# A change to a kernel

A Trainium2 kernel in raw Bass. Each change is traced through the code before it is run; then its result is given, and at the end why.

## The inputs

From the reference program:

~~~python
D_MODEL = 1024
BATCH = 1
SEQ = 512
DEPTH = 2
N_MIXERS = 2
BLOCK_Q = 128
EPS = 1e-6
FOX_HEADS = 16
FOX_HEAD_DIM = D_MODEL // FOX_HEADS
FOX_IN = 3 * D_MODEL + FOX_HEADS
FORGET_BIAS_INIT = 3.0
MLA_HEADS = 16
MLA_Q_RANK = 384
MLA_KV_RANK = 256
MLA_NOPE_DIM = 64
MLA_ROPE_DIM = 32
MLA_V_DIM = 64
MLA_QK_DIM = MLA_NOPE_DIM + MLA_ROPE_DIM
MLA_IN = MLA_Q_RANK + MLA_KV_RANK + MLA_ROPE_DIM
ROPE_THETA = 10000.0
N_GROUPS = 4
EXPERTS_PER_GROUP = 4
N_EXPERTS = N_GROUPS * EXPERTS_PER_GROUP
TOP_K_IN_GROUP = 2
D_EXPERT = 256
N_FOX_LAYERS = (DEPTH + 1) // 2
N_MLA_LAYERS = DEPTH // 2
DEPTH_2 = 1
CHUNK = 64
MIX_WIDTH = D_MODEL
CONV_WIDTH = MIX_WIDTH // 2
CONV_KSIZE = 31
RW_WIDTH = MIX_WIDTH - CONV_WIDTH
RW_HEAD_DIM = 64
RW_HEADS = RW_WIDTH // RW_HEAD_DIM
LORA_W = 64
LORA_A = 64
LORA_G = 128
RW_PROJ = 3 * RW_WIDTH + LORA_W + LORA_A + LORA_G
IN_PROJ = 2 * CONV_WIDTH + RW_PROJ
PEER_HEADS = 8
PEER_NKEYS = 128
PEER_TOPK = 16
PEER_QDIM = 256
LN_EPS = 1e-5
def setup_inputs(seed=0):
    out = dict(first_inputs(seed))
    for name, value in second_inputs(seed + 1).items():
        if name != "x":
            out[name + "_2"] = value
    return out
def setup_inputs(seed=0):
    import zlib
    import numpy as np
    out = dict(_drawn_inputs(seed))
    spreads = {}
    factors = {'b_ada': 3.082,
     'mix_norm': 7.409,
     'ffn_norm': 3.352,
     'fox_q_norm': 7.809,
     'fox_k_norm': 8.0,
     'mla_q_lat_norm': 8.0,
     'mla_kv_lat_norm': 8.0,
     'mla_q_norm': 8.0,
     'mla_k_norm': 8.0,
     'moe_b_grp': 8.0,
     'moe_b_rt': 8.0,
     'cond_b_2': 5.15,
     'conv_b_2': 8.0,
     'conv_ln_g_2': 55.103,
     'conv_ln_b_2': 200.0,
     'rw_w2_2': 38.852,
     'rw_a0_2': 8.0,
     'rw_kk_2': 61.047,
     'rw_ka_2': 35.507,
     'rw_rk_2': 4.498,
     'rw_lnx_g_2': 64.0,
     'rw_lnx_b_2': 200.0,
     'ln1_b_2': 2.804,
     'ln2_b_2': 2.781}
    for name, (base, spread) in spreads.items():
        noise = np.random.default_rng([zlib.crc32(name.encode()), seed]).standard_normal(out[name].shape)
        drawn = base * np.exp(spread * noise) if base else spread * noise
        out[name] = __import__('jax').numpy.asarray(drawn.astype(out[name].dtype))
    for name, factor in factors.items():
        out[name] = (out[name] * factor).astype(out[name].dtype)
    return out
~~~

## The kernel

This version passes the check below. Parts that the changes do not touch are left out, as marked.

~~~python
import math
from contextlib import ExitStack, contextmanager
import numpy as np
import concourse.bass as bass
from concourse import mybir
F32 = mybir.dt.float32
F32R = mybir.dt.float32r
BF16 = mybir.dt.bfloat16
I32 = mybir.dt.int32
U32 = mybir.dt.uint32
ACT = mybir.ActivationFunctionType
ALU = mybir.AluOpType
# ... lines 13 to 15 left out
TILES = SEQ // P
D = 1024
KD = D // P
BANK = 512
HALF = 256
# ... lines 21 to 24 left out
HEADS = 16
FOX_DK = D // HEADS
DV = 64
Q_RANK, KV_RANK, NOPE, ROPE = 384, 256, 64, 32
# ... lines 29 to 33 left out
class Stage:
    before = None
    def __init__(self, nc, name):
        self.nc, self.name, self.ctx, self.sem_ctx, self.sems = nc, name, ExitStack(), ExitStack(), []
    def sb(self, name, shape, dtype=F32):
        return self.ctx.enter_context(self.nc.sbuf_tensor(f"{self.name}_{name}", list(shape), dtype))
    def ps(self, name, shape, dtype=F32):
        return self.ctx.enter_context(self.nc.psum_tensor(f"{self.name}_{name}", list(shape), dtype))
# ... lines 42 to 48 left out
    def block(self):
        with self.nc.Block() as block:
            if Stage.before is not None:
# ... lines 52 to 58 left out
    def __exit__(self, *error):
        if Stage.before is not None:
            Stage.before.sem_ctx.close()
        Stage.before = self
# ... lines 63 to 68 left out
        cls.before = None
# ... lines 70 to 77 left out
def constants(nc, a, g):
    with Stage(nc, "const") as s:
        loaded = s.sem("loaded")
        with s.block() as block:
            @block.sync
            def _(sp):
                sp.dma_start(g.ident[:], a["ident"]).then_inc(loaded, 16)
# ... lines 85 to 88 left out
def modulation(nc, g, name, c_dram, w_dram, b_dram):
    CH, SLOTS = HALF_ROWS * D // BANK, 3
    with Stage(nc, name) as s:
# ... lines 92 to 95 left out
        ring = s.sb("ring", [P, SLOTS, KD, BANK])
        acc = s.ps("acc", [P, SLOTS, BANK])
# ... lines 98 to 101 left out
        with s.block() as block:
# ... lines 103 to 114 left out
            def _(act):
# ... lines 116 to 118 left out
                with act.Fori(0, CH // SLOTS) as i:
                    for u in range(SLOTS):
                        act.wait_ge(summed, SLOTS * i + u + 1)
                        nc.scalar.copy(mod[:, bass.ds((SLOTS * i + u) * BANK, BANK)], acc[:, u]).then_inc(kept, 1)
# ... lines 123 to 128 left out
            def _(pe):
                pe.wait_ge(rep, 2)
                pe.wait_ge(small, 32)
                with pe.Fori(0, CH // SLOTS) as i:
                    for u in range(SLOTS):
# ... lines 134 to 137 left out
                        nc.tensor.matmul(acc[:, u], ones[:], bias[:, bass.ds((SLOTS * i + u) * BANK, BANK)],
                                         start=False, stop=True).then_inc(summed, 1)
class SideSums:
    RING = 3
    def __init__(self, nc, s, g, w_dram, room, first, count):
        self.nc, self.g, self.w_dram = nc, g, w_dram
        self.first, self.steps = first, KD * count
# ... lines 145 to 174 left out
def normed(nc, g, name, kind, gain=None, first=None, rows_dram=None, late=None, late_bias=None):
    SHIFT, SCALE, HALVES, BANKS = 0, 1, D // BANK, 4
    with Stage(nc, name) as s:
        SLOTS = 2 if rows_dram is None else TILES
# ... lines 179 to 188 left out
        if late is not None:
            sums, bias, ones = s.sb("sums", [P, HALF_ROWS, D]), s.sb("bias", [1, HALF_ROWS, D]), s.sb("ones", [P, P])
            acc = s.ps("acc", [P, BANKS, BANK])
# ... lines 192 to 194 left out
        with s.block() as block:
            @block.sync
            def _(sp):
                if late is not None:
# ... lines 199 to 201 left out
                if gain is not None:
                    sp.dma_start(gain_row[:], gain).then_inc(loaded, 16)
                if rows_dram is not None:
# ... lines 205 to 209 left out
            def _(act):
                def keep_late(n):
                    m = late_rows[n // HALVES] * HALVES + n % HALVES
                    act.wait_ge(summed, n + 1)
                    nc.scalar.copy(g.mod[:].rearrange("p j d -> p (j d)")[:, m * BANK:(m + 1) * BANK], acc[:, n % BANKS]).then_inc(mod_kept, 1)
# ... lines 215 to 220 left out
                if late is not None:
# ... lines 222 to 225 left out
                if late is not None:
# ... lines 227 to 234 left out
            def _(dve):
                then = Chain(dve, order)
                if late is not None:
# ... lines 238 to 252 left out
                if late is not None:
                    dve.wait_ge(mod_kept, HALVES)
                if gain is not None:
# ... lines 256 to 261 left out
                for t in range(TILES):
# ... lines 263 to 271 left out
                    if late is not None and t == 0:
                        dve.wait_ge(mod_kept, 2 * HALVES)
                    nc.vector.tensor_tensor(h[:, t % SLOTS], h[:, t % SLOTS], g.mod[:, SHIFT], ALU.add).then_inc(shifted, 1)
                    if first is not None and t == 0:
# ... lines 276 to 278 left out
            def _(pe):
                if late is not None:
                    for n in range(HALF_ROWS * HALVES):
                        j, columns = late_rows[n // HALVES], slice(n % HALVES * BANK, (n % HALVES + 1) * BANK)
# ... lines 283 to 286 left out
                for t in range(TILES):
# ... lines 288 to 290 left out
                    for k in range(KD):
                        last = nc.tensor.transpose(pt[:, t % 2, k], h[:, t % SLOTS, k * P:(k + 1) * P], g.ident[:])
# ... lines 293 to 305 left out
def project_rows(nc, name, lhs, kc, w_dram, chunks, width, keep=None, gate=None, x=None, alpha=1.0, side=None):
    assert chunks % 2 == 0
    with Stage(nc, name) as s:
# ... lines 309 to 312 left out
        acc = s.ps("acc", [P, 2, TILES, BANK])
# ... lines 314 to 319 left out
        with s.block() as block:
            @block.sync
            def _(sp):
# ... lines 323 to 329 left out
                if side is None:
# ... lines 331 to 349 left out
            def _(act):
# ... lines 351 to 353 left out
                def step(n, u, i):
                    for t in range(TILES):
                        if keep is not None:
# ... lines 357 to 364 left out
                if keep is not None:
# ... lines 366 to 370 left out
            def _(dve):
# ... lines 372 to 374 left out
                def step(n, u, i):
                    for t in range(TILES):
                        if keep is None:
# ... lines 378 to 390 left out
                if keep is None:
# ... lines 392 to 394 left out
                if side is None:
# ... lines 396 to 401 left out
def turn_rows(nc, g, name, rows, chunks, turned):
    with Stage(nc, name) as s:
        pt = s.ps("pt", [P, 4, TILES, P])
        done, kept = s.sem("done"), s.sem("kept")
        with s.block() as block:
            @block.tensor
            def _(pe):
                for c in range(chunks):
                    if c >= 4:
                        pe.wait_ge(kept, c - 3)
                    for t in range(TILES):
                        last = nc.tensor.transpose(pt[:, c % 4, t], rows[:, t, c * P:(c + 1) * P], g.ident[:])
# ... lines 414 to 464 left out
def forget_gates(nc, g, name, w_dram, b_dram, scratch, cum_q, cum_k):
    with Stage(nc, name) as s:
# ... lines 467 to 473 left out
        with s.block() as block:
# ... lines 475 to 484 left out
            def _(pe):
# ... lines 486 to 490 left out
                for t in range(TILES):
                    last = nc.tensor.transpose(turned[:, t], cum[:, t * P:(t + 1) * P], g.ident[:HEADS, :HEADS])
# ... lines 493 to 497 left out
                then(nc.scalar.activation(size[:], z[:], ACT.Abs))
                then(nc.scalar.activation(small[:], size[:], ACT.Exp, scale=-1.0))
                then(nc.scalar.activation(soft[:], small[:], ACT.Ln, bias=1.0))
            @block.vector
            def _(dve):
                then = Chain(dve, order)
                then(nc.vector.memset(ones[:], 1.0))
                dve.wait_ge(loaded, 32)
                dve.wait_ge(summed, 1)
                then(nc.vector.tensor_scalar(z[:], logits[:], b[:], None, ALU.add))
                then(nc.vector.tensor_scalar(low[:], z[:], 0.0, None, ALU.min))
                dve.wait_ge(steps, 3)
                then(nc.vector.tensor_tensor(logs[:], low[:], soft[:], ALU.subtract))
                then(nc.vector.tensor_scalar(z[:], ones[:], 0.0, None, ALU.mult))
                then(nc.vector.tensor_tensor_scan(cum[:], ones[:], logs[:], 0.0, ALU.mult, ALU.add))
                dve.wait_ge(turn, 1)
                then(nc.vector.tensor_copy(cum_q[:], turned[:]))
def attention(nc, g, name, q, k, v, o, dk, side, v_step=DV, v_at=0, cum_q=None, cum_k=None):
    STEPS, LOOP = TILES * HEADS, 2 * TILES
    LOOPS = STEPS // LOOP
    AHEAD = 2
    with Stage(nc, name) as s:
        qs, ks = s.sb("qs", [P, TILES, dk]), s.sb("ks", [P, TILES, dk])
        qT, kT = s.sb("qT", [dk, 2, SEQ]), s.sb("kT", [dk, 2, SEQ])
        z, p = s.sb("z", [P, 2, SEQ]), s.sb("p", [P, 2, SEQ])
        pT = s.sb("pT", [P, 2, TILES, P])
        low, total, inv = s.sb("low", [P, 2]), s.sb("total", [P, TILES]), s.sb("inv", [P, 2])
        tq, tk = s.ps("tq", [dk, SEQ]), s.ps("tk", [dk, SEQ])
        scores, tp = s.ps("scores", [P, 2, SEQ]), s.ps("tp", [P, 2, TILES, P])
        out = s.ps("out", [P, 2, BANK])
        copied, turned, kept = s.sem("copied"), s.sem("turned"), s.sem("kept")
        scored, biased, masked, maxed = s.sem("scored"), s.sem("biased"), s.sem("masked"), s.sem("maxed")
        raised, p_turned, p_kept = s.sem("raised"), s.sem("p_turned"), s.sem("p_kept")
        started = s.sem("started")
        mixed, inverted, done = s.sem("mixed"), s.sem("inverted"), s.sem("done")
        side = side(s)
        def part(start, size):
            return slice(start, start + size) if isinstance(start, int) else bass.ds(start, size)
        def step(k, r):
            return LOOP * k + r, 2 * k + r // TILES, r // TILES % 2, r % TILES
        def slots(slot):
            for n in range(1, STEPS):
                slot((n - 1) // LOOP, (n - 1) % LOOP + 1)
        def exists(k, r):
            return not isinstance(k, int) or LOOP * k + r < STEPS
        with s.block() as block:
            @block.sync
            def _(sp):
                side.move(sp, 0, side.steps)
            @block.gpsimd
            def _(pool):
                with pool.Fori(0, HEADS) as h:
                    pool.wait_ge(turned, h + 1)
                    nc.gpsimd.tensor_copy(qs[:], q[:, :, bass.ds(h * dk, dk)]).then_inc(copied, 1)
                    nc.gpsimd.tensor_copy(ks[:], k[:, :, bass.ds(h * dk, dk)]).then_inc(copied, 1)
            @block.tensor
            def _(pe):
                def turn_head(h):
                    pe.wait_ge(copied, 2 * h + 2)
                    pe.wait_ge(kept, 2 * h + 2)
                    pe.sem_inc(started, 1)
                    for src, dst in ((qs, tq), (ks, tk)):
                        for t in range(TILES):
                            last = nc.tensor.transpose(dst[:, t * P:(t + 1) * P], src[:, t], g.ident[:])
                    last.then_inc(turned, 1)
                def score(k, r):
                    n, h, u, i = step(k, r)
                    width = (i + 1) * P
                    pe.wait_ge(kept, 2 * h + 4)
                    pe.wait_ge(biased, n + 1)
                    nc.tensor.matmul(scores[:, i % 2, :width], qT[:, u, i * P:(i + 1) * P], kT[:, u, :width],
                                     start=True, stop=True).then_inc(scored, 1)
                def turn(k, r):
                    n, h, u, i = step(k, r)
                    pe.wait_ge(raised, n + 1 + AHEAD)
                    pe.wait_ge(p_kept, n + 1)
                    for j in range(i + 1):
                        last = nc.tensor.transpose(tp[:, i % 2, j], p[:, i % 2, j * P:(j + 1) * P], g.ident[:])
                    last.then_inc(p_turned, 1)
                def mix(k, r):
                    n, h, u, i = step(k, r)
                    pe.wait_ge(p_kept, n + 1 + AHEAD)
                    pe.wait_ge(done, n + 1 + TILES - AHEAD)
                    for j in range(i + 1):
                        last = nc.tensor.matmul(out[:, i % 2, :DV], pT[:, i % 2, j], v[:, j, part(h * v_step + v_at, DV)],
                                                start=(j == 0), stop=(j == i))
                    last.then_inc(mixed, 1)
                def slot(k, r):
                    if exists(k, r + 2):
# ... lines 587 to 592 stand in the diff
                pe.sem_inc(scored, 2 * TILES)
                pe.sem_inc(p_turned, AHEAD)
                pe.sem_inc(mixed, AHEAD)
                turn_head(0)
                for r in range(3):
                    score(0, r)
                turn(0, 0)
                turn_head(1)
                slots(slot)
                mix(LOOPS - 1, LOOP - 1)
            @block.scalar
            def _(act):
                def keep_head(h, u):
                    act.wait_ge(turned, h + 2)
                    act.wait_ge(scored, TILES * h + TILES)
                    nc.scalar.copy(qT[:, u], tq[:]).then_inc(kept, 1)
                    nc.scalar.copy(kT[:, u], tk[:]).then_inc(kept, 1)
                def raise_(k, r):
                    n, h, u, i = step(k, r)
                    width = (i + 1) * P
                    act.wait_ge(maxed, n + 1)
                    act.wait_ge(p_turned, n + 1)
                    act.wait_ge(done, n + 1)
                    nc.scalar.activation(p[:, i % 2, :width], z[:, i % 2, :width], ACT.Exp, bias=low[:, i % 2:i % 2 + 1],
                                         accum_out=total[:, i:i + 1]).then_inc(raised, 1)
                def keep(k, r):
                    n, h, u, i = step(k, r)
                    act.wait_ge(p_turned, n + 1 + AHEAD)
                    act.wait_ge(mixed, n + 1)
                    nc.scalar.copy(pT[:, i % 2, :i + 1], tp[:, i % 2, :i + 1]).then_inc(p_kept, 1)
                def slot(k, r):
                    if exists(k, r + 1):
                        raise_(k, r + 1)
                    keep(k, r)
                    if r % TILES == 0 and exists(k, r + TILES):
                        keep_head(2 * k + r // TILES + 1, (r // TILES + 1) % 2)
                act.sem_inc(kept, 2)
                act.sem_inc(raised, AHEAD)
                act.sem_inc(p_kept, AHEAD)
                keep_head(0, 0)
                raise_(0, 0)
                raise_(0, 1)
                keep(0, 0)
                keep_head(1, 1)
                slots(slot)
            @block.vector
            def _(dve):
                def bias(k, r):
                    n, h, u, i = step(k, r)
                    width = (i + 1) * P
                    dve.wait_ge(scored, n + 1 + 2 * TILES)
                    dve.wait_ge(raised, n + 1)
                    if cum_q is None:
                        nc.vector.tensor_copy(z[:, i % 2, :width], scores[:, i % 2, :width]).then_inc(biased, 1)
                    else:
                        nc.vector.scalar_tensor_tensor(
                            z[:, i % 2, :width], scores[:, i % 2, :width], cum_q[:, i, part(h, 1)],
                            cum_k[:, part(h, 1), :width].rearrange("p o t -> p (o t)"),
                            ALU.add, ALU.subtract).then_inc(biased, 1)
                    dve.wait_ge(biased, n + 1 + AHEAD)
                    diagonal = z[:, i % 2, i * P:width]
                    nc.vector.tensor_tensor(diagonal, diagonal, g.causal[:], ALU.add).then_inc(masked, 1)
                    dve.wait_ge(masked, n + 1)
                    nc.vector.tensor_reduce(low[:, i % 2:i % 2 + 1], z[:, i % 2, :width], AX, ALU.max,
                                            negate=True).then_inc(maxed, 1)
                def divide(k, r):
                    n, h, u, i = step(k, r)
                    dve.wait_ge(mixed, n + 1 + AHEAD)
                    nc.vector.reciprocal(inv[:, i % 2:i % 2 + 1], total[:, i:i + 1]).then_inc(inverted, 1)
                    dve.wait_ge(inverted, n + 1)
                    nc.vector.tensor_scalar(o[:, i, part(h * DV, DV)], out[:, i % 2, :DV], inv[:, i % 2:i % 2 + 1],
                                            None, ALU.mult).then_inc(done, 1)
                def slot(k, r):
                    if exists(k, r + 2):
                        bias(k, r + 2)
                    divide(k, r - 1)
                    n = LOOP * k + r
                    for m in range(side.steps * (n - 1) // (STEPS - 1), side.steps * n // (STEPS - 1)):
                        side.add(dve, m)
                dve.sem_inc(biased, AHEAD)
# ... lines 673 to 681 left out
        earlier, number = s.sb("earlier", [P, P]), s.sb("number", [P, TILES])
# ... lines 683 to 695 left out
        more, upto, before = s.sb("more", [P, GROUPS]), s.sb("upto", [P, GROUPS]), s.sb("before", [P, GROUPS])
# ... lines 697 to 841 left out
def landing(g, rising, extra=None):
    places = [g.hT[:, 2 * m:2 * m + 2].rearrange("p a (b n) -> p (a b) n", n=P) for m in range(4)]
    if extra is not None:
# ... lines 845 to 855 left out
def expert_blocks(nc, g, name, layer, at, raw, w_in, early, rows_dram, out_dram, gate_up, down, gate_row):
    STEPS, BLOCKS_, HALVES, FK = TOKEN_BLOCKS * PER_GROUP, TOKEN_BLOCKS, D // BANK, D_EXPERT // P
    FIXED = GROUPS * PER_GROUP
    assert FIXED % DN_SLOTS == 0 and STEPS % DN_SLOTS == 0
    with Stage(nc, name) as s:
        s.adopt(w_in, early)
        gu_hi, gu_lo = s.sb("gu_hi", [P, 2, KD, BANK], F32R), s.sb("gu_lo", [P, 2, KD, BANK], F32R)
# ... lines 863 to 869 left out
        risen = s.ps("risen", [P, 2, BANK])
        flipped = s.ps("flipped", [P, 2, BANK])
        low = s.ps("low", [P, HALVES, BANK])
# ... lines 873 to 891 left out
        with s.block() as block:
# ... lines 893 to 949 left out
            def _(pe):
                def turn_rows_of(b):
# ... lines 952 to 954 left out
                    for k in range(KD):
                        last = nc.tensor.transpose(turned[:, k], rows[:, b % 2, k * P:(k + 1) * P], g.ident[:])
# ... lines 957 to 968 left out
                def turn_bent(n):
# ... lines 970 to 972 left out
                    for f in range(FK):
                        last = nc.tensor.transpose(flipped[:, n % 2, f * P:(f + 1) * P], bent[:, n % 2, f * P:(f + 1) * P], g.ident[:])
                    last.then_inc(bent_turned, 1)
                def lower(n):
# ... lines 977 to 984 left out
                    for half in range(HALVES):
                        for f in range(FK):
                            last = nc.tensor.matmul(low[:, half], bent_t[:, n % 2, f], dn_slot(n)[:, f, half * BANK:(half + 1) * BANK],
# ... lines 988 to 1037 left out
            def _(dve):
# ... lines 1039 to 1052 left out
                def gate(b):
# ... lines 1054 to 1056 left out
                    for half in range(HALVES):
                        columns = slice(half * BANK, (half + 1) * BANK)
# ... lines 1059 to 1075 left out
def split_latents(nc, g, name, kv, rope_rows, pos_dram, freq_dram, k, cos, sin):
    HALF = ROPE // 2
# ... lines 1078 to 1080 left out
    with Stage(nc, name) as s:
        pos_i, pos = s.sb("pos_i", [P, TILES], I32), s.sb("pos", [P, TILES])
        freq = s.sb("freq", [P, HALF])
        angle, turns, size = (s.sb(x, [P, TILES, HALF]) for x in ("angle", "turns", "size"))
# ... lines 1085 to 1087 left out
        with s.block() as block:
# ... lines 1089 to 1097 left out
            def _(dve):
# ... lines 1099 to 1102 left out
                then(v.tensor_tensor(angle[:], pos[:].unsqueeze(2).to_broadcast([P, TILES, HALF]),
                                     freq[:].unsqueeze(1).to_broadcast([P, TILES, HALF]), ALU.mult))
# ... lines 1105 to 1120 left out
def rotate(nc, name, rows, cos, sin):
    HALF = ROPE // 2
    with Stage(nc, name) as s:
        parts = s.sb("parts", [P, 2, 4, HEADS, HALF])
        times, turned = s.sem("times"), s.sem("turned")
        jobs = [(r, t) for r in rows for t in range(TILES)]
        with s.block() as block:
            @block.vector
            def _(dve):
                v = nc.vector
                for n, (r, t) in enumerate(jobs):
                    heads = r[:, t].rearrange("p (h d) -> p h d", h=HEADS)
                    x1, x2 = heads[:, :, NOPE:NOPE + HALF], heads[:, :, NOPE + HALF:]
                    c, d = (y[:, t].unsqueeze(1).to_broadcast([P, HEADS, HALF]) for y in (cos, sin))
# ... lines 1135 to 1152 left out
def turn_cols(nc, g, name, cols, chunks, keeps):
    with Stage(nc, name) as s:
        pt = s.ps("pt", [P, 2, chunks, P])
        done, kept = s.sem("done"), s.sem("kept")
        with s.block() as block:
            @block.tensor
            def _(pe):
                for t in range(TILES):
                    if t >= 2:
                        pe.wait_ge(kept, t - 1)
                    for c in range(chunks):
                        last = nc.tensor.transpose(pt[:, t % 2, c], cols[:, c, t * P:(t + 1) * P], g.ident[:])
# ... lines 1165 to 1170 left out
def hybrid_in(nc, g, name, w_in_dram, conv_w, conv_b, pT, out, side):
    PAD, CONV_CHUNKS, SLOTS = TAPS - 1, 2 * CC, 2
    with Stage(nc, name) as s:
# ... lines 1174 to 1177 left out
        acc = s.ps("acc", [P, SLOTS, BANK])
# ... lines 1179 to 1382 left out
def rwkv(nc, g, name, a, o, y):
# ... lines 1384 to 1406 left out
    with Stage(nc, f"{name}_solve") as s:
# ... lines 1408 to 1412 left out
        pair, mid = s.ps("pair", [P, 2, BANK]), s.ps("mid", [P, 2, BANK])
# ... lines 1414 to 1418 left out
        with s.block() as block:
# ... lines 1420 to 1450 left out
            def _(pe):
# ... lines 1452 to 1460 left out
                def mix(m):
# ... lines 1462 to 1469 left out
                    nc.tensor.matmul(mid[feats[m], m % 2, HALF:], rows["kappa"][:, t, cols[m]], value_in[:, m % 2],
# ... lines 1471 to 1485 left out
            def _(act):
                for m, (t, c, h) in enumerate(units):
# ... lines 1488 to 1490 left out
                    nc.scalar.copy(new[c][feats[m], spans_of[m]], mid[feats[m], m % 2, HALF:].rearrange("p (n v) -> p n v", n=BLOCKS)).then_inc(kept, 1)
# ... lines 1492 to 1522 left out
    with Stage(nc, f"{name}_spans") as s:
# ... lines 1524 to 1526 left out
        mid, out = s.ps("mid", [P, 2, BANK]), s.ps("out", [P, 2, BANK])
# ... lines 1528 to 1531 left out
        with s.block() as block:
# ... lines 1533 to 1582 left out
            def _(dve):
# ... lines 1584 to 1592 left out
                for m, (t, c, h) in enumerate(units):
# ... lines 1594 to 1601 left out
                    v.tensor_tensor(step[feats[m], c, spans_of[m]], state[feats[m], m % 2, 0],
                                    g.ident[feats[m], feats[m]].unsqueeze(1).to_broadcast([RW_DIM, BLOCKS, RW_DIM]), ALU.add).then_inc(step_kept, 1)
# ... lines 1604 to 1613 left out
    with Stage(nc, f"{name}_state") as s:
        heads = s.sb("heads", [P, 2])
        acc = s.ps("acc", [P, 2, 2, RC, RW_DIM])
        rest = s.ps("rest", [P, 2, BANK])
# ... lines 1618 to 1743 left out
def peer_scores(nc, name, hi, lo, w_dram, keys_dram, value, at):
    LISTS = 2 * PEER_HEADS
    with Stage(nc, name) as s:
# ... lines 1747 to 1751 left out
        made, scores = s.ps("made", [P, 2, BANK]), s.ps("scores", [P, 2, TILES, KEYS])
# ... lines 1753 to 1827 left out
def peer_mix(nc, g, name, hi, lo, rows, value, at, w_dram, z_dram, x_dram, a, acc_rows):
    CHUNKS, HALVES, T, STORES = KEYS, D // BANK, TILES - 1, 3
    PIECES, GROUPS_, KEPT = 13, P // GROUP, 3 * HOME
    BANK_TOKENS = BANK // KEYS
    with Stage(nc, name) as s:
# ... lines 1833 to 1852 left out
        both = s.sb("both", [P, PEER_HEADS, WIDE])
# ... lines 1854 to 1863 left out
        low, risen = s.ps("low", [P, T, HALVES, BANK]), s.ps("risen", [P, 2, BANK])
# ... lines 1865 to 1907 left out
        with s.block() as block:
# ... lines 1909 to 1983 left out
            def _(pe):
                up = lambda w, n, k: w[:, n % 3, k * P:(k + 1) * P]
                def turn(j):
                    pe.wait_ge(picked, j + 1)
                    for part, taken in enumerate((flat(found[:, 0]), flat(found[:, 1]), gates[:, 1])):
                        last = nc.tensor.transpose(low[:, 2, j % 2, part * P:(part + 1) * P], taken, g.ident[:])
# ... lines 1990 to 1999 left out
                for n in range(CHUNKS):
# ... lines 2001 to 2007 left out
                    if turn_at(n) is not None:
                        turn(turn_at(n))
                    if group_at(n) is not None:
# ... lines 2011 to 2013 left out
                for m in range(CHUNKS):
# ... lines 2015 to 2017 left out
                    for t in range(T):
                        for half in range(HALVES):
                            columns = slice(half * BANK, (half + 1) * BANK)
# ... lines 2021 to 2024 left out
            def _(act):
# ... lines 2026 to 2060 left out
                for n in range(CHUNKS):
# ... lines 2062 to 2068 left out
                    if turn_at(n) is not None:
                        keep_turned(turn_at(n))
                    if group_at(n) is not None:
# ... lines 2072 to 2081 left out
            def _(dve):
# ... lines 2083 to 2186 left out
                for n in range(CHUNKS):
                    split(n + 2)
                    for c in dots_at[n - 2]:
                        add(c)
                    group = group_at(n + 1)
                    if group is not None:
                        make_rows(group)
                    for p in pieces_at(n):
                        piece(p)
                    for c in dots_at[n]:
                        dot(c)
                make(0)
                make(1)
                cut(0)
                make(2)
                cut(1)
                for m in range(CHUNKS + 2):
                    if m + 2 < CHUNKS:
                        cut(m + 2)
                        split(CHUNKS + m + 2)
                        if m + 3 < CHUNKS:
                            make(m + 3)
                    for c in dots_at[CHUNKS + m - 2]:
                        add(c)
                    for c in dots_at[CHUNKS + m]:
                        dot(c)
                dve.wait_ge(added, PICKS + 1)
                dve.wait_ge(x_back, 16)
                v.tensor_tensor(acc_rows, acc_rows, g.mod[:, 2], ALU.mult).then_inc(gated, 1)
                dve.wait_ge(gated, 1)
                v.scalar_tensor_tensor(g.x[:, 0], g.x[:, 0], ALPHA, acc_rows, ALU.mult, ALU.add).then_inc(done, 1)
                dve.wait_ge(lowered, CHUNKS)
                for t in range(T):
                    part = got[:, t, :D]
                    v.tensor_tensor(part, low[:, t].rearrange("p a n -> p (a n)"), g.mod[:, 2], ALU.mult).then_inc(gated, 1)
                    dve.wait_ge(gated, t + 2)
                    v.scalar_tensor_tensor(g.x[:, t + 1], g.x[:, t + 1], ALPHA, part, ALU.mult, ALU.add).then_inc(done, 1)
def peer(nc, g, name, a, rows, sum_rows):
    with ExitStack() as own:
        hi, lo = (own.enter_context(nc.sbuf_tensor(f"{name}_h_{x}", [P, KD, SEQ], F32R)) for x in ("hi", "lo"))
        z_dram, w_dram = (nc.dram_tensor(f"{name}_{x}", [KEYS, P, DENSE], F32, kind="Internal").ap() for x in ("z", "w"))
        x_dram = nc.dram_tensor(f"{name}_x", [P, TILES, D], F32, kind="Internal").ap()
        split_rows(nc, g, f"{name}_split", hi, lo)
        lists = [P, TILES, 2 * PEER_HEADS, TOP]
        with nc.sbuf_tensor(f"{name}_value", lists, F32) as value, nc.sbuf_tensor(f"{name}_at", lists, U32) as at:
            peer_scores(nc, f"{name}_scores", hi, lo, a["peer_wq"], a["peer_keys"], value, at)
            peer_mix(nc, g, f"{name}_mix", hi, lo, rows, value, at, w_dram, z_dram, x_dram, a, sum_rows)
def build_program(nc, a, out):
    with ExitStack() as own:
        def sb(name, shape, dtype=F32):
            return own.enter_context(nc.sbuf_tensor(name, shape, dtype))
        g = Global()
        g.x = sb("x", [P, TILES, D])
        g.hT = sb("hT", [P, KD, SEQ])
        g.mod = sb("mod", [P, HALF_ROWS, D])
        g.ident, g.causal, g.iota = sb("ident", [P, P]), sb("causal", [P, P]), sb("iota", [P, P])
        g.c_act = sb("c_act", [P, 2, KD])
        g.gu_got, g.dn_got, g.rows_in, g.fetched = ([own.enter_context(nc.semaphore(f"{x}{u}")) for u in range(n)] for x, n in (
            ("gu_got", GU_SLOTS), ("dn_got", DN_SLOTS), ("rows_in", 2), ("fetched", TILES)))
        constants(nc, a, g)
        g.side_sums = nc.dram_tensor("side_sums", [LATE_ROWS, P, D], F32, kind="Internal").ap()
        bias = a["side_b"]
        modulation(nc, g, "ada0", a["c_both"], a["w_ada0"], a["b_ada"])
        normed(nc, g, "fox_norm", "rms", a["mix_gain"][0])
        fox(nc, g, a)
        moe(nc, g, a, 0, late=0, late_bias=bias)
        normed(nc, g, "mla_norm", "rms", a["mix_gain"][1], late=3, late_bias=bias)
        mla(nc, g, a)
        moe(nc, g, a, 1, late=6, late_bias=bias)
        normed(nc, g, "hybrid_norm", "ln", late=9, late_bias=bias)
        hybrid(nc, g, a)
        layer_norm_rows(nc, g, "ln1", a["ln1_g"], a["ln1_b"])
        with nc.sbuf_tensor("peer_rows", [P, D], F32) as rows, nc.sbuf_tensor("peer_sum_rows", [P, D], F32) as sum_rows:
            normed(nc, g, "peer_norm", "ln", first=rows[:], late=12, late_bias=bias)
            peer(nc, g, "peer", a, rows[:], sum_rows[:])
        layer_norm_rows(nc, g, "ln2", a["ln2_g"], a["ln2_b"])
        with Stage(nc, "store") as s:
            stored = s.sem("stored")
            with s.block() as block:
                @block.sync
                def _(sp):
                    sp.dma_start(out.rearrange("o (t p) d -> p (o t) d", p=P), g.x[:]).then_inc(stored, 16)
                    sp.wait_ge(stored, 16)
# ... lines 2270 to 2275 stand in the diff
    with nc.sbuf_tensor("fox_o", [P, TILES, D], F32) as o:
        with ExitStack() as own:
            qkv = own.enter_context(nc.sbuf_tensor("fox_qkv", [P, TILES, 3 * D], F32))
            q, k, v = (qkv[:, :, j * D:(j + 1) * D] for j in range(3))
            project_rows(nc, "fox_in", g.hT, KD, a["fox_w_in"], 3 * D // HALF, HALF, keep=qkv, side=lambda s: SideSums(nc, s, g, a["side_w"], o, 0, 5))
            cum_q = own.enter_context(nc.sbuf_tensor("fox_cum_q", [P, TILES, HEADS], F32))
            cum_k = own.enter_context(nc.sbuf_tensor("fox_cum_k", [P, HEADS, SEQ], F32))
            sums = nc.dram_tensor("fox_sums", [HEADS, SEQ], F32, kind="Internal").ap()
            forget_gates(nc, g, "fox_gates", a["fox_w_f"], a["fox_b_f"], sums, cum_q, cum_k)
            head_norms(nc, "fox_heads", [(q, a["fox_q_norm"], FOX_DK ** -0.5), (k, a["fox_k_norm"], 1.0)], FOX_DK)
            attention(nc, g, "fox_attn", q, k, v, o, FOX_DK, lambda s: SideSums(nc, s, g, a["side_w"], hidden_room(g), 6, 2), cum_q=cum_q, cum_k=cum_k)
        turn_rows(nc, g, "fox_turn", o, KD, g.hT)
        project_rows(nc, "fox_out", g.hT, KD, a["fox_w_out"], D // HALF, HALF, gate=g.mod[:, 2], x=g.x, side=lambda s: SideSums(nc, s, g, a["side_w"], o, 5, 1))
def mla(nc, g, a):
    def sides(room, first, count):
        return lambda s: SideSums(nc, s, g, a["side_w"], room, first, count)
    kq, kkv = Q_RANK // P, KV_RANK // P
    with nc.sbuf_tensor("mla_low", [P, TILES, Q_RANK + KV_RANK + ROPE], F32) as low, nc.sbuf_tensor("mla_o", [P, TILES, HEADS * DV], F32) as o:
        project_rows(nc, "mla_in", g.hT, KD, a["mla_w_in"], 2, (Q_RANK + KV_RANK + ROPE) // 2, keep=low, side=sides(o, 8, 1))
        head_norms(nc, "mla_q_lat", [(low[:, :, :Q_RANK], a["mla_q_lat"], 1.0)], Q_RANK, heads=1)
        head_norms(nc, "mla_kv_lat", [(low[:, :, Q_RANK:Q_RANK + KV_RANK], a["mla_kv_lat"], 1.0)], KV_RANK, heads=1)
        turn_rows(nc, g, "mla_turn_low", low, kq + kkv, g.hT)
        with ExitStack() as own:
            def sb(name, shape):
                return own.enter_context(nc.sbuf_tensor(f"mla_{name}", shape, F32))
            q, k, kv = sb("q", [P, TILES, HEADS * QK]), sb("k", [P, TILES, HEADS * QK]), sb("kv", [P, TILES, HEADS * (NOPE + DV)])
            cos, sin = sb("cos", [P, TILES, ROPE // 2]), sb("sin", [P, TILES, ROPE // 2])
            project_rows(nc, "mla_uq", g.hT[:, :kq], kq, a["mla_w_uq"], 4, HEADS * QK // 4, keep=q)
            project_rows(nc, "mla_ukv", g.hT[:, kq:kq + kkv], kkv, a["mla_w_ukv"], 4, BANK, keep=kv)
            split_latents(nc, g, "mla_split", kv, low[:, :, Q_RANK + KV_RANK:], a["positions"], a["freq"], k, cos, sin)
            head_norms(nc, "mla_heads", [(q, a["mla_q_norm"], QK ** -0.5), (k, a["mla_k_norm"], 1.0)], QK)
            rotate(nc, "mla_rotate", (q, k), cos, sin)
            attention(nc, g, "mla_attn", q, k, kv, o, QK, sides(hidden_room(g), 9, 2), v_step=NOPE + DV, v_at=NOPE)
        turn_rows(nc, g, "mla_turn", o, KD, g.hT)
        project_rows(nc, "mla_out", g.hT, KD, a["mla_w_out"], D // HALF, HALF, gate=g.mod[:, 2], x=g.x, side=sides(o, 11, 1))
def moe(nc, g, a, layer, late, late_bias):
    name = f"moe{layer}"
    rows_dram = nc.dram_tensor(f"{name}_rows", [SEQ, D], F32, kind="Internal").ap()
    out_dram = nc.dram_tensor(f"{name}_out", [TOKEN_BLOCKS * P, D], F32, kind="Internal").ap()
    gate_up, down = a[f"moe_gate_up{layer}"], a[f"moe_down{layer}"]
    with ExitStack() as own:
        raw = own.enter_context(nc.sbuf_tensor(f"{name}_raw", [P, GU_SLOTS, KD, BANK], F32))
        early = ExitStack()
        w_in = [early.enter_context(nc.semaphore(f"{name}_w_in{u}")) for u in range(GU_SLOTS)]
        at = Global()
        at.token = own.enter_context(nc.sbuf_tensor(f"{name}_token", [P, TOKEN_BLOCKS], U32))
        at.weight = own.enter_context(nc.sbuf_tensor(f"{name}_weight", [P, TOKEN_BLOCKS, PER_GROUP], F32))
        at.place = own.enter_context(nc.sbuf_tensor(f"{name}_place", [P, TILES], U32))
        at.row = own.enter_context(nc.sbuf_tensor(f"{name}_row", [P, TOKEN_BLOCKS - GROUPS, PER_GROUP], U32))
        expert_fetch(nc, f"{name}_fetch", raw, w_in, gate_up)
        normed(nc, g, f"moe_norm{layer}", "rms", a["ffn_gain"][layer], rows_dram=rows_dram, late=late, late_bias=late_bias)
        route(nc, g, f"moe_route{layer}", a["moe_w_route"][layer], a["moe_b_route"][layer], a["earlier"], a["number"], at)
        expert_blocks(nc, g, f"{name}_blocks", layer, at, raw, w_in, early, rows_dram, out_dram, gate_up, down, g.mod[:, 2])
def hybrid(nc, g, a):
    with nc.sbuf_tensor("hybrid_y", [P, TILES, D], F32) as y:
        with ExitStack() as own:
            o = Global()
            o.alpha, o.beta, o.kappa, o.rho, o.grown, o.value = (
                own.enter_context(nc.sbuf_tensor(f"rw_{x}", [P, RC, SEQ], F32))
                for x in ("alpha", "beta", "kappa", "rho", "grown", "value"))
            o.gate = own.enter_context(nc.sbuf_tensor("rw_gate", [P, TILES, RW], F32))
            o.bonus = own.enter_context(nc.sbuf_tensor("rw_bonus", [P, TILES, RW_HEADS], F32))
            with nc.sbuf_tensor("hybrid_pT", [P, IN_CHUNKS, SEQ], F32) as pT:
                with nc.sbuf_tensor("conv_cols", [P, CC, SEQ], F32) as conv:
                    hybrid_in(nc, g, "hybrid_in", a["w_in"], a["conv_w"], a["conv_b"], pT, conv,
                              lambda s: SideSums(nc, s, g, a["side_w"], y, 12, 3))
                    with nc.sbuf_tensor("conv_rows", [P, TILES, CONV], F32) as conv_rows:
                        turn_cols(nc, g, "conv_turn", conv, CC, [conv_rows[:, t].rearrange("p (c n) -> p c n", n=P) for t in range(TILES)])
                        conv_norm(nc, g, "conv_norm", conv_rows, a["conv_gain"], a["conv_shift"], y)
                rwkv_inputs(nc, g, "rw_in", a, pT, o)
            rwkv(nc, g, "rw", a, o, y)
        turn_rows(nc, g, "hybrid_turn", y, KD, g.hT)
        project_rows(nc, "hybrid_out", g.hT, KD, a["w_out"], D // HALF, HALF, gate=g.mod[:, 2], x=g.x, alpha=ALPHA)
def row_chunks(w, width):
    k, n = w.shape
    return w.reshape(k // P, P, n // width, width).transpose(2, 1, 0, 3)
def side_rows(w):
    return w.reshape(KD, P, -1, D).transpose(2, 0, 1, 3).reshape(-1, P, D)
def in_columns(v):
    return v.reshape(-1, P).T
def everywhere(v):
    return np.broadcast_to(v[..., None, :], v.shape[:-1] + (P, v.shape[-1]))
def shape_constants():
    i = np.arange(P)
    same = i[:, None] // SPAN == i[None] // SPAN
    before, upto = i[:, None] < i[None], i[:, None] <= i[None]
    half = ROPE // 2
    return {
        "ident": np.eye(P),
# ... lines 2365 to 2375 left out
def laid_out(x):
# ... lines 2377 to 2381 left out
    return {
# ... lines 2383 to 2385 left out
        "w_ada0": row_chunks(x["w_ada"][0][:, :HALF_ROWS * D], BANK), "b_ada": x["b_ada"][0:1, :HALF_ROWS * D],
# ... lines 2387 to 2389 left out
        "fox_w_in": row_chunks(fox_w[:, :3 * D], HALF),
# ... lines 2391 to 2393 left out
        "fox_w_out": row_chunks(x["fox_w_out"][0], HALF),
        "mla_w_in": row_chunks(x["mla_w_in"][0], (Q_RANK + KV_RANK + ROPE) // 2),
        "mla_q_lat": everywhere(x["mla_q_lat_norm"][0]), "mla_kv_lat": everywhere(x["mla_kv_lat_norm"][0]),
        "mla_w_uq": row_chunks(x["mla_w_uq"][0], HEADS * QK // 4), "mla_w_ukv": row_chunks(x["mla_w_ukv"][0], BANK),
        "mla_q_norm": everywhere(x["mla_q_norm"][0]), "mla_k_norm": everywhere(x["mla_k_norm"][0]),
        "mla_w_out": row_chunks(x["mla_w_out"][0], HALF),
# ... lines 2400 to 2408 left out
        "w_out": row_chunks(x["w_out_2"], HALF),
# ... lines 2410 to 2428 left out
~~~

## The check

Each version is built for the chip and then run in the instruction-level simulator with its race detector on. The run must end, and the outputs must be finite and agree with the reference within bounds. A version can fail by a data race, a semaphore race, a deadlock, NaN or inf, wrong values, a read of memory that it has not written, or a refusal by the build. The simulator fills memory that was never written with NaN and refuses most reads of bytes that still belong to an earlier tile. The race detector takes semaphore waits and drains, with what follows from them, as order. Queue order serves between TensorE's matmuls and transposes, except in the row-tile case below; on another engine it does not order a compute instruction's write after an earlier compute instruction's read, whatever the distance. It also counts as data races, when nothing orders them, two engines on one PSUM bank and 32-partition quadrant, reads included; two matmuls from different row tiles of one tiling mode into one bank and quadrant; and two Pool instructions in which different Q7 cores both read or both write the same 16 partitions, the cores being counted from each operand's start partition. A wait on an engine's compute instruction covers its earlier compute instructions. Most reads of SBUF or PSUM bytes last written under another tensor's name are refused, padding included.

## Change 1, to the kernel above

~~~diff
--- before.py
+++ after.py
@@ -587,6 +587,8 @@
                         score(k, r + 2)
                     turn(k, r)
                     mix(k, r - 1)
+                    if cum_q is not None and r % 2 == 0:
+                        nc.tensor.matmul(out[:, (r - 1) % 2, HALF:], g.ident[:], g.x[:, r % TILES, :HALF], start=True, stop=True)
                     if r % TILES == 0 and exists(k, r + TILES):
                         turn_head(2 * k + r // TILES + 1)
                 pe.sem_inc(turned, 1)
@@ -2270,6 +2272,9 @@
         Stage.finish(nc)
 class Global:
     pass
+def idle_products(nc, g, out, count):
+    for n in range(count):
+        nc.tensor.matmul(out, g.ident[:], g.x[:, n % TILES, :BANK], start=True, stop=True)
 def hidden_room(g):
     return g.hT.rearrange("p (a b) n -> p a (b n)", a=SideSums.RING + 1)
 def fox(nc, g, a):
~~~

### Trace

1. The diff, hunk by hunk.
- Hunk 1: in the TensorE `slot` of `attention`, after `mix(k, r - 1)`, one matmul is added when `cum_q is not None and r % 2 == 0`. It writes PSUM `out[:, (r - 1) % 2, HALF:]` and reads `g.ident` and `g.x[:, r % TILES, :HALF]`, with `start=True, stop=True`. It has no wait and no increment.
- Hunk 2: adds the function `idle_products`. No call is added.

2. Hunk 2. The function is only defined, so it emits no instruction.

3. Where hunk 1 is active. `fox` passes `cum_q=cum_q`; `mla` does not. Only `fox_attn` changes. TILES = 512/128 = 4, STEPS = 64, LOOP = 8. `slots` runs n = 1..63 with k = (n-1)//8 and r = (n-1)%8+1, so r is 1..8. The new matmul is issued at r = 2, 4, 6, 8; the final k = 7 ends at r = 7, so its last one is at r = 6. For even r, (r-1)%2 = 1, so the target is always `out[:, 1, 256:512]`.

4. Legality. The stationary operand is `g.ident`, [128,128] fp32 in SBUF. The moving operand is [128,256] fp32 in SBUF. The output is [128,256] fp32 in PSUM, inside one bank, since `out` is [P, 2, BANK] with 512 fp32 = 2 KiB per slot. No allocation is added. `g.ident` is loaded in `constants` and is already read by the transposes of this stage. The load of `g.x` is in lines left out. No printed line of `attention` writes `g.x`; the side room is `hidden_room(g)`, a view of `g.hT`. The operands fit.

5. Do the written-bits spoil an accumulation? Write N = LOOP*k + r for the slot. `mix(k, r-1)` is step n = N-1 with i = (r-1)%4, so it writes bank i%2 = 1 for even r: the same bank as the new matmul. Its group j = 0..i ends before the new matmul in TensorE queue order. The Trainium skill, "PSUM — Partial Sum Buffer", states that a first matmul clears the bits over the whole bank but not the data, and that matmuls start and complete in program order. Columns 0..63 keep the finished sum. The next bank-1 group, step n+2, opens with `start=(j == 0)`. Values survive; both matmuls use all 128 rows, so no row tiles differ.

6. Who reads bank 1 after mix n? `last.then_inc(mixed, 1)` sits on the last matmul of the mix. With `pe.sem_inc(mixed, AHEAD)`, mixed reaches n+3 when mix n completes. `divide` does `dve.wait_ge(mixed, n + 1 + AHEAD)`, which is n+3, then the reciprocal, `dve.wait_ge(inverted, n + 1)`, then `tensor_scalar(o[...], out[:, i % 2, :DV], ...)`. That reads bank 1, columns 0..63, on all 128 partitions.

7. Is the new matmul ordered against that read? Two ways are possible.
- Matmul before read: VectorE would need a wait on the new matmul or on a later TensorE instruction. The wait on `mixed` covers mix n and earlier instructions only; the new matmul comes after it. The other TensorE wait on VectorE is `dve.wait_ge(scored, n + 1 + 2 * TILES)` in `bias`. In VectorE slot N, `bias(k, r + 2)` runs before `divide(k, r - 1)` and waits for score N+2. On TensorE, `score(k, r + 2)` opens slot N, ahead of `turn`, `mix` and the new matmul. It does not cover it. Indirect order through ScalarE: `raised` at N+3 in `bias` is raise N (initial 2), whose TensorE wait is `p_turned` N+1, turn N-2, earlier again.
- Read before matmul: TensorE would need `done` from divide n. The new matmul has no wait, and divide n cannot finish before mix n, whose waits are the last ones ahead of it. `pe.wait_ge(done, n + 1 + TILES - AHEAD)` is done ≥ n+3. The preload of `done` is in lines left out. Whatever it is, this wait precedes mix n and so cannot be met by divide n.

8. Trips by hand.
- First: N = 2 (k=0, r=2). Mix 1, i = 1, two matmuls to bank 1, mixed = 4. The new matmul writes bank 1 with `g.x[:, 2]`. Divide 1 waits mixed ≥ 4 and reads bank 1. Its preceding `bias(0,4)` waits scored ≥ 13, score 4, issued at the head of TensorE slot 2.
- Middle: N = 32 (k=3, r=8). Mix 31, i = 3, bank 1, mixed = 34. The new matmul comes before `turn_head(9)`... 2*3+2+1 = 9, whose waits follow it. Divide 31 is released at 34.
- Last: N = 62 (k=7, r=6). Mix 61, i = 1, mixed = 64; `exists(7, 8)` is false, so no bias precedes divide 61.
In every trip a TensorE write and a VectorE read of bank 1 stand unordered.

9. Do disjoint columns help? The write is on 256..511 and the read on 0..63. The same skill title states that two engines on one bank and quadrant collide even on disjoint columns, and the check counts this as a data race. All four quadrants are shared.

10. Remaining places. Semaphore counts are unchanged, so no new semaphore race or deadlock arises. Columns 256..511 have no printed reader.

11. Forecast. The build should accept the matmul, and values would be intact by step 5. The unordered pair on bank 1 of `out` exists on every schedule, first at slot N = 2 of `fox_attn`, between the new matmul and the `tensor_scalar` of divide 1. The expected first failure is a PSUM bank conflict reported as a data race.

Verdict before the run: it fails with a data race (chance of passing: 5 in 100).

### Result

The version failed with a data race.

~~~text
PsumBankConflict: PSUM bank conflict (core 0): DVE READ(fox_attn_out) and the earlier PE WRITE(fox_attn_out) both use PSUM bank 7, partitions 0-31, and nothing orders them: the earlier instruction is PE instruction #1281 and engine DVE is only synchronized with PE instructions through #1280.
Prior Instruction I-1548 :  PE Matmult out=[dt.float32@fox_attn_out_set+768:[[1024, 128], [1, 256]]] in=[dt.float32@x_set+2048:[[4096, 128], [1, 256]], dt.float32@ident_set:[[128, 128], [1, 128]]] start_tensor_calc=True stop_tensor_calc=True tile_size=(128, 128) tile_position=(0, 0) 
Current Instruction I-3030 : DVE TensorScalarPtr wait:S[fox_attn_inverted]>=2 out=[dt.float32@fox_o_set+1024:[[4096, 128], [1, 64]]] in=[dt.float32@fox_attn_out_set+512:[[1024, 128], [1, 64]], dt.float32@fox_attn_inv_set+1:[[2, 128], [1, 1]]] op0=AluOpType.mult reverse0=False op1=AluOpType.bypass reverse1=False apply_transpose=False is_tensor_scalar_addr=False is_scalar_tensor_tensor=False is_tensor_tensor_scan=False negate_second_output=False  update:S[fox_attn_done]++1
~~~

## Trying a fix

Step 7 found this: PE #1281, the added matmul, follows mix 1 (#1280, where DVE's wait ends), and divide 1 reads the bank (7) it writes. The matmul needs done before it and mixed after it; the place inside `mix`, between its waits and its group, has both.

~~~diff
--- before.py
+++ after.py
@@ -579,4 +579,6 @@
                     pe.wait_ge(p_kept, n + 1 + AHEAD)
                     pe.wait_ge(done, n + 1 + TILES - AHEAD)
+                    if cum_q is not None and r % 2 == 1:
+                        nc.tensor.matmul(out[:, i % 2, HALF:], g.ident[:], g.x[:, (r + 1) % TILES, :HALF], start=True, stop=True)
                     for j in range(i + 1):
                         last = nc.tensor.matmul(out[:, i % 2, :DV], pT[:, i % 2, j], v[:, j, part(h * v_step + v_at, DV)],
@@ -588,6 +590,4 @@
                     turn(k, r)
                     mix(k, r - 1)
-                    if cum_q is not None and r % 2 == 0:
-                        nc.tensor.matmul(out[:, (r - 1) % 2, HALF:], g.ident[:], g.x[:, r % TILES, :HALF], start=True, stop=True)
                     if r % TILES == 0 and exists(k, r + TILES):
                         turn_head(2 * k + r // TILES + 1)
~~~

The `mixed` increment now follows the extra matmul, so divide n is ordered after it. The wait on `done` likely covers divide n-2, the previous reader of this bank, as the unchanged group already needs. The group's own start overwrites columns 0..63 afterwards. Counts stay equal; the final mix gains one matmul, 32 instead of 31. The remaining risk lies in left-out lines, chiefly the preload of `done` and the order around `g.x`, and is small. Chance of passing: 94 in 100.

The patched version passed the check.

The run confirms that the extra matmul in `mix`, ahead of the matmul that increments `mixed`, leaves no race; the patched version was not run on a chip. This cures the fault and adds no wait. It gives up the overlap of that matmul with divide n, whose release now stands behind it. That `done` covers divide n-2 was a guess at a left-out preload, in line with the pass. No other printed place needs mending.

## Why change 1 failed

Two engines on one bank and quadrant need an order, even on disjoint columns. The check applies this rule, and the Trainium skill, "PSUM — Partial Sum Buffer", states it. Before the change, `mixed` sat on the last write to the bank ahead of the read, so the wait of `divide` covered every such write.

By that skill page a chip is harmed too: an overlap raises `PSUM_COLLISION` and corrupts reads. Whether the two overlap in time was not run.

The trace in hindsight. Steps 7, 8 and 9 decided the case, and they hold.

Three points touched left-out lines:
- Step 4 did not have the load of `g.x`.
- Step 7 did not have the preload of `done`, and argued without it.
- Step 7's list of VectorE waits omitted `side.add`, whose body is not printed. The message settles the point for the reported pair by giving how far VectorE is synchronized with TensorE.

The build accepted the operands. Step 5's claim that values survive was not run for this version. The patched version, in which the extra matmul stands before the group instead of after it, kept its values within bounds.

To carry over. When a filler matmul is added into spare columns of a PSUM bank that another engine uses, check that each access of that engine to the same bank and quadrant is ordered before or after it. One way is to place it after the wait that frees the bank and before the matmul whose increment releases the reader; a wait or an increment of its own can give the order too. Disjoint columns of one bank and quadrant give no protection.
